# A change to a kernel

A Trainium2 kernel in raw Bass. Each change is traced through the code before it is run; then its result is given, and at the end why.

## The inputs

From the reference program:

~~~python
D_MODEL = 1024
BATCH = 1
SEQ = 1024
DEPTH = 1
DEC_BATCH = 8
DEC_SEQ = 1
PAST_LEN = 2048
PAGE_SIZE = 128
NSA_HEADS = 8
NSA_KV_HEADS = 2
NSA_HPG = NSA_HEADS // NSA_KV_HEADS
HEAD_DIM = 64
CMP_LEN = 32
CMP_STRIDE = 16
CMP_RATIO = CMP_LEN // CMP_STRIDE
CMP_HIDDEN = 256
SEL_BLOCK = 64
SEL_TOPK = 16
WINDOW = 512
Q_BLOCK = 128
SEL_BIG = 1e9
HG_HEADS = 4
HG_DK = 128
HG_DV = 128
HG_CHUNK = 64
REL_BUCKETS = 32
REL_MAX_DIST = 4096
D_FF = ((8 * D_MODEL // 3 + 127) // 128) * 128
CONV_W = 3
DN_ALPHA = (2.0 * DEPTH) ** 0.25
DN_BETA = (8.0 * DEPTH) ** -0.25
LN_EPS = 1e-5
NSA_QW = NSA_HEADS * HEAD_DIM
NSA_KVW = NSA_KV_HEADS * HEAD_DIM
HG_KW = HG_HEADS * HG_DK
HG_VW = HG_HEADS * HG_DV
IN_SIZES = (NSA_QW,) + (NSA_KVW,) * 6 + (3 * NSA_HEADS, HG_KW, HG_KW, HG_VW, HG_VW, 2 * D_MODEL)
D_IN = sum(IN_SIZES)
kernel_name = "nsa_hgrn2_parallel_deepnorm_adaln_step"
~~~

The reference program's inputs, by name, type and shape:

~~~text
x_prompt: float32 [1, 1024, 1024]
x_sample: float32 [8, 1, 1024]
cache_cmp_k: float32 [1, 160, 128, 2, 64]
cache_cmp_v: float32 [1, 160, 128, 2, 64]
cache_sel_k: float32 [1, 160, 128, 2, 64]
cache_sel_v: float32 [1, 160, 128, 2, 64]
cache_win_k: float32 [1, 8, 512, 2, 64]
cache_win_v: float32 [1, 8, 512, 2, 64]
state_hgrn: float32 [1, 8, 4, 128, 128]
state_ffn_conv: float32 [1, 8, 2, 2816]
page_table: int32 [8, 16]
c_prompt: float32 [1, 1024]
c_sample: float32 [8, 1024]
rel_table: float32 [32, 8]
hg_lower_bounds: float32 [2, 512]
w_ada: float32 [1, 1024, 6144]
b_ada: float32 [1, 6144]
w_in: float32 [1, 1024, 5400]
cmp_w1: float32 [1, 2, 2048, 256]
cmp_b1: float32 [1, 2, 256]
cmp_w2: float32 [1, 2, 256, 64]
cmp_b2: float32 [1, 2, 64]
cmp_pe: float32 [1, 2, 32, 64]
w_nsa_o: float32 [1, 512, 1024]
hg_norm_w: float32 [1, 128]
w_hg_o: float32 [1, 512, 1024]
w_out: float32 [1, 1024, 1024]
ln1_g: float32 [1, 1024]
ln1_b: float32 [1, 1024]
w_up: float32 [1, 1024, 2816]
w_gate: float32 [1, 1024, 2816]
conv_w: float32 [1, 3, 2816]
conv_b: float32 [1, 2816]
w_down: float32 [1, 2816, 1024]
ln2_g: float32 [1, 1024]
ln2_b: float32 [1, 1024]
~~~

## The kernel

This version passes the check below. Parts that the changes do not touch are left out, as marked.

~~~python
from contextlib import ExitStack
from collections import namedtuple
import math
import numpy as np
import concourse.bass as bass
from concourse import mybir
ALU = mybir.AluOpType
ACT = mybir.ActivationFunctionType
AX = mybir.AxisListType
F32 = mybir.dt.float32
F32R = mybir.dt.float32r
I32 = mybir.dt.int32
U32 = mybir.dt.uint32
P = 128
# ... lines 15 to 17 left out
NT = L // P
# ... lines 19 to 51 left out
    half = BUCKETS // 2
# ... lines 53 to 88 left out
def build(nc, a, o):
# ... lines 90 to 92 left out
    def sem(name):
        if name in stores:
            return stores[name]
        held.append(nc.alloc_semaphore(name))
        return held[-1]
# ... lines 98 to 101 left out
    def sb(where, name, shape, dt=F32, side=None):
        return where.enter_context(nc.sbuf_tensor(name, shape, dt, side=side))
    with ExitStack() as ctx:
        PS = ctx.enter_context(nc.psum_tensor("PS", [P, 8, 512], F32))
# ... lines 106 to 118 left out
        with ExitStack() as left:
            with ExitStack() as att:
                with ExitStack() as dec:
                    with ExitStack() as h:
# ... lines 123 to 142 left out
                        m["rows"] = sb(dec, "cache_rows", [P, NB], I32, side="right")
# ... lines 144 to 164 left out
                        R, NF = NB * HEADS, PAST // SELB - 2
# ... lines 166 to 212 left out
                small = nc.alloc_sbuf_tensor_at("dec_columns", [P, 4, HH * NB], F32, offset=ada_at)
                m["fd"], m["qd"], m["kd"], m["eend"] = (small[:, x, :].rearrange("p (h b) -> p h b", h=HH) for x in range(4))
                m["hl"] = [m["h_low0"][:, :]] + [m["h_low"][:, k, :] for k in range(1, KD)]
                m["nref"] = nc.alloc_sbuf_tensor_at("minus_middle", [P, HH, NT], F32, offset=low_at + 1024)
                m["E"], m["X"] = at("decays", [P, 3, L], 18592), at("X", [P, 3, L], 30880)
                m["hp"] = {x: sem("hp_" + x) for x in ("diff_done", "exp_done", "mul_done", "mulq_done", "nref_ready")}
                project_hgrn(nc, a, o, m, PS, sem, at, nc.alloc_sbuf_tensor_at("scan_keep", [P, P], F32, offset=low_at))
                m["hl"] = [m["h_low"][:, k, :] for k in range(KD)]
                m["state"] = nc.alloc_sbuf_tensor_at("state", [P, 2, DV], F32, offset=low_at)
                m["mix"] = at("mix", [P, KD, T], 33024)
                m["G1"] = at("merge_gate_1", [P, KD, T], 0)
                assert map0 == low0 + 66048
                m["w_out_raw"], m["w_out_lo"] = at("w_out_raw", [P, KD, D], -66048), at("w_out_lo", [P, KD, D], -66048)
                m["w_out_hi"], m["w_out_hi2"] = at("w_out_hi", [P, 6, D], 0), at("w_out_hi2", [P, 2, D], 66048)
                hgrn_and_merge(nc, a, o, m, PS, sem, at)
            give_back()
            m["w_high"] = [m["w_out_hi"][:, k, :] for k in range(6)] + [m["w_out_hi2"][:, k, :] for k in range(2)]
            m["w_low"] = [m["w_out_lo"][:, k, :] for k in range(KD)]
        m["h2l"] = sb(ctx, "part_lo_2", [P, KD, T], side="right")
        m["h2h"] = sb(ctx, "part_hi_2", [P, KD, T], side="right")
        def low(name, shape, offset, dt=F32):
            return nc.alloc_sbuf_tensor_at(name, shape, dt, offset=low0 + offset)
        m["ff_raw"] = low("w_raw", [P, 3, D], 98976)
        m["ff_wh"], m["ff_wl"] = low("w_ff_hi", [P, 2, KD, P], 111264), low("w_ff_lo", [P, 2, KD, P], 119456)
        m["ff_cw"], m["ff_old"] = low("conv_wT", [P, 4 * FT], 127648), low("oldT", [P, FT, NB, 2], 128000)
        ff = {x: sem("fu_" + x) for x in ("mm_done", "hi_done", "lo_done")}
        ff["raw_in"] = [sem(f"fu_raw_in{i}") for i in range(3)]
        m["ff_sems"] = ff
        output_projection(nc, a, o, m, PS, sem, low)
        ffn(nc, a, o, m, PS, sem, low)
Programs = namedtuple("Programs", ("sync", "gpsimd", "tensor", "scalar", "vector"))
class Count:
    def __init__(self, eng, sem, n=0):
        self.eng, self.sem, self.n = eng, sem, n
    def __call__(self, ins):
        self.n += 1
        ins.then_inc(self.sem, 1)
        return self
    def wait(self):
        self.eng.wait_ge(self.sem, self.n)
    def then(self, ins):
        self(ins)
        self.wait()
LATE = (4, 5, 6, 7, 8, 9, 10, 11)
def modulation_and_norm(nc, a, o, m, PS, sem):
    ident, adaT, hTh, hTl, epsc, cT, bT, gsum = (m[x] for x in ("ident", "adaT", "hTh", "hTl", "epsc", "cT", "bT", "gsum"))
    w_dram = a["w_ada"][0].rearrange("(k p) n -> p k n", p=P)
    consts_in, c_in, x_in = sem("m_consts_in"), sem("m_c_in"), [sem("m_x_in0"), sem("m_x_in1")]
    WR = 3
    w_in = [sem(f"m_w_in{i}") for i in range(WR)]
    silu_done, cT_done, cT_ready, ada_done = sem("m_silu_done"), sem("m_cT_done"), sem("m_cT_ready"), sem("m_ada_done")
    var_ready, std_ready, dve, xn_ready = sem("m_var_ready"), sem("m_std_ready"), sem("m_dve"), sem("m_xn_ready")
    mods_ready, xT_done, hT_act, hT_dve = sem("m_mods_ready"), sem("m_xT_done"), sem("m_hT_act"), sem("m_hT_dve")
    row_read, rowT_done, hi_done, hi_done_dve, lo_pool, lo_dve = (sem("m_" + x) for x in (
        "row_read", "rowT_done", "hi_done", "hi_done_dve", "lo_pool", "lo_dve"))
    early = (0, 2, 1, 3)
    pieces = [(4 * (p // 4 % 2) + p % 4, p // 8) for p in range(16)] + [(None, None)]
    DECODE = 16
    by_act = 6
    hi_dve = (6, 7)
    hi_act = tuple(p for p in range(DECODE + 1) if p not in hi_dve)
    pool_first, pool_then = (0, 1, 2, 3), (8, 9, 10, 11, 12, 13, DECODE)
    dve_first, dve_then = (6, 7, 4, 5), (14, 15)
    weights = m["w_att"]
    with ExitStack() as st:
        def sb(name, shape, dt=F32):
            return st.enter_context(nc.sbuf_tensor(name, shape, dt))
        w = sb("w_ada_sb", [P, WR, KD, 512])
        x = sb("x", [P, NT + 1, D])
        hT = sb("hT", [P, KD, T])
        arow = sb("ada_rows", [P, 2, 512])
        c = sb("c_rows", [NB + 1, D])
        brow = sb("b_ada_rows", [6 * KD, P])
        stats = sb("stats", [P, NT + 1, 2, 6])
        mv = sb("mv", [P, NT + 1, 2])
        sd = sb("sd", [P, NT + 1])
        sc1 = sb("sc1", [P, KD, NB + 1])
        rows = [P] * NT + [NB]
        block = st.enter_context(nc.Block())
        def part(t, p):
            k, half = pieces[p]
            return t[:, :, L:T] if p == DECODE else t[:, k, 512 * half:512 * half + 512]
        def wait_hT(eng, p):
            if p < by_act:
                eng.wait_ge(hT_act, p + 1)
            else:
                eng.wait_ge(hT_dve, p - by_act + 1)
        def lower(eng, p, done):
            if p in hi_dve:
                eng.wait_ge(hi_done_dve, hi_dve.index(p) + 1)
            else:
                eng.wait_ge(hi_done, hi_act.index(p) + 1)
            eng.tensor_tensor(part(hTl, p).bitcast(F32R), part(hT, p), part(hTh, p), ALU.subtract).then_inc(done, 1)
        @block.sync
        def _(sp):
            sp.dma_start(ident[:, :], a["c_ident"][:, :]).then_inc(consts_in, 16)
            sp.dma_start(brow[:, :], a["b_ada"].rearrange("o (t p) -> (o t) p", p=P)).then_inc(consts_in, 16)
            sp.dma_start(gsum[:, :], a["c_groupsum"][:, :]).then_inc(consts_in, 16)
            sp.dma_start(c[0:NB, :], a["c_sample"][:, :]).then_inc(c_in, 16)
            sp.dma_start(c[NB:NB + 1, :], a["c_prompt"][:, :]).then_inc(c_in, 16)
            xs = a["x_prompt"][0].rearrange("(t p) n -> p t n", p=P)
            def block_in(n):
                if n >= WR:
                    sp.wait_ge(ada_done, n - WR + 1)
                sp.dma_start(w[:, n % WR], w_dram[:, :, 512 * early[n]:512 * early[n] + 512]).then_inc(w_in[n % WR], 16)
            sp.dma_start(x[:, 0:4, :], xs[:, 0:4, :]).then_inc(x_in[0], 16)
            block_in(0)
            block_in(1)
            sp.dma_start(x[:, 4:NT, :], xs[:, 4:NT, :]).then_inc(x_in[1], 16)
            sp.dma_start(x[0:NB, NT, :], a["x_sample"][:, 0, :]).then_inc(x_in[1], 16)
            block_in(2)
            block_in(3)
            sp.wait_ge(ada_done, 2)
            att_dram = a["w_in"][0].rearrange("(k p) n -> p k n", p=P)
            for u in range(2):
                z0 = (Z_KC, Z_KS)[u]
                for s in range(2):
                    weights.room(sp, 2 * u + s)
                    sp.dma_start(weights.raw[:, s, :, 0:2 * GD], att_dram[:, 4 * s:4 * s + 4, z0:z0 + 2 * GD]).then_inc(weights.raw_in[s], 16)
        @block.tensor
        def _(pe):
            pe.wait_ge(consts_in, 48)
            pe.transpose(PS[:, 1, 0:6 * KD], brow[:, :], ident[0:6 * KD, 0:6 * KD])
            pe.wait_ge(silu_done, 1)
            for k in range(KD):
                last = pe.transpose(PS[:, 1, 64 + 9 * k:64 + 9 * k + 9], c[:, P * k:P * k + P], ident[0:NB + 1, 0:NB + 1])
            last.then_inc(cT_done, 1)
            pe.wait_ge(cT_ready, 2)
            def rows_of(n):
                pe.wait_ge(w_in[n % WR], 16 * (n // WR + 1))
                if n >= 2:
                    pe.wait_ge(row_read, n - 1)
                for half in range(2):
                    for q in range(4):
                        k = 4 * half + q
                        last = pe.matmul(PS[32 * q:32 * q + 32, 6 + n % 2, :], cT[:, k, :], w[:, n % WR, k, :], start=half == 0, stop=half == 1)
                last.then_inc(ada_done, 1)
            def rows_back(n):
                pe.wait_ge(row_read, n + 1)
                for j in range(4):
                    at = 9 * (4 * (n % 2) + j)
                    last = pe.matmul(PS[:, n // 2, at:at + 9], arow[:, n % 2, P * j:P * j + P], gsum[:, :], start=True, stop=True)
                last.then_inc(rowT_done, 1)
            def x_transposed(p):
                k, half = pieces[p]
                pe.wait_ge(xn_ready, NT if half else 4)
                if p >= 4:
                    wait_hT(pe, p - 4)
                for q in range(4):
                    last = pe.transpose(PS[:, 2 + p % 4, P * q:P * q + P], x[:, 4 * half + q, P * k:P * k + P], ident[:, :])
                last.then_inc(xT_done, 1)
            for n in range(2):
                rows_of(n)
                rows_back(n)
            for p in range(4):
                x_transposed(p)
            rows_of(2)
            rows_back(2)
            for p in range(4, 8):
                x_transposed(p)
            rows_of(3)
            rows_back(3)
            for p in range(8, 12):
                x_transposed(p)
            pe.wait_ge(mods_ready, 2)
            def decode_transposed():
                pe.wait_ge(xn_ready, NT + 1)
                for k in range(KD):
                    last = pe.transpose(PS[:, 0, NB * k:NB * k + NB], x[0:NB, NT, P * k:P * k + P], ident[0:NB, 0:NB])
                last.then_inc(xT_done, 1)
            pe.wait_ge(lo_pool, len(pool_first))
            pe.wait_ge(lo_dve, len(dve_first))
            weights.ready(pe, 0)
            for e in range(FIRST):
                if e == 3:
                    wait_hT(pe, 12)
                product(pe, PS[:, EVENT_BANK[e], 0:2 * GD], of_h(m, P * e, P), of_w(weights, 0, 0, 2 * GD), KD).then_inc(m["pa_mm"], 1)
                if e == 0:
                    for p in range(12, 16):
                        x_transposed(p)
                    decode_transposed()
        @block.scalar
        def _(act):
            act.wait_ge(c_in, 32)
            act.activation(c[:, :], c[:, :], ACT.Silu).then_inc(silu_done, 1)
            act.wait_ge(var_ready, 1)
            act.activation(sd[:, 0:4], mv[:, 0:4, 1], ACT.Sqrt, bias=epsc[:, :]).then_inc(std_ready, 1)
            def second_roots():
                act.wait_ge(var_ready, 2)
                act.activation(sd[:, 4:NT], mv[:, 4:NT, 1], ACT.Sqrt, bias=epsc[:, :]).then_inc(std_ready, 1)
                act.activation(sd[0:NB, NT:NT + 1], mv[0:NB, NT, 1:2], ACT.Sqrt, bias=epsc[0:NB, :]).then_inc(std_ready, 1)
            def row_copy(n):
                act.wait_ge(ada_done, n + 1)
                if n >= 2:
                    act.wait_ge(rowT_done, n - 1)
                act.activation(arow[:, n % 2, :], PS[:, 6 + n % 2, :], ACT.Copy).then_inc(row_read, 1)
            def high(p):
                wait_hT(act, p)
                act.activation(part(hTh, p).bitcast(F32R), part(hT, p), ACT.Copy).then_inc(hi_done, 1)
            def high_weights(s):
                act.wait_ge(weights.raw_in[s], 16)
                act.wait_ge(ada_done, 3)
                act.activation(r32(weights.hi[:, 0, 4 * s:4 * s + 4, 0:2 * GD]), weights.raw[:, s, :, 0:2 * GD], ACT.Copy)\
                    .then_inc(weights.hi_done, 1)
            row_copy(0)
            row_copy(1)
            act.wait_ge(mods_ready, 1)
            def modulate(p):
                k = pieces[p][0]
                act.wait_ge(xT_done, p + 1)
                act.activation(part(hT, p), PS[:, 2 + p % 4, :], ACT.Identity, bias=adaT[:, k, NB:NB + 1], scale=sc1[:, k, NB:NB + 1])\
                    .then_inc(hT_act, 1)
            for p in range(4):
                modulate(p)
                high(p)
            second_roots()
            row_copy(2)
            row_copy(3)
            high_weights(0)
            high_weights(1)
            act.wait_ge(mods_ready, 2)
            modulate(4)
            modulate(5)
            for p in hi_act[4:]:
                high(p)
        @block.vector
        def _(v):
            own = Count(v, dve)
            own(v.memset(epsc[:, :], EPS))
            own.then(v.memset(cT[:, :, :], 0.0))
            v.wait_ge(cT_done, 1)
            v.tensor_copy(bT[:, :], PS[:, 1, 0:6 * KD]).then_inc(cT_ready, 1)
            v.tensor_copy(cT[:, :, 0:NB + 1], PS[:, 1, 64:64 + 9 * KD].rearrange("p (k n) -> p k n", n=9)).then_inc(cT_ready, 1)
            def normalized(x_part, mine):
                v.wait_ge(x_in[x_part], 16 * (x_part + 1))
                for t in mine:
                    for hf in range(2):
                        own(v.bn_stats(stats[0:rows[t], t, hf, :], x[0:rows[t], t, 512 * hf:512 * hf + 512]))
                own.wait()
                for t in mine:
                    last = v.bn_aggr(mv[0:rows[t], t, :], stats[0:rows[t], t, :, :])
                last.then_inc(var_ready, 1)
                if x_part == 0:
                    v.wait_ge(std_ready, 1)
                    own.then(v.reciprocal(sd[:, 0:4], sd[:, 0:4]))
                else:
                    v.wait_ge(std_ready, 3)
                    own(v.reciprocal(sd[:, 4:NT], sd[:, 4:NT]))
                    own.then(v.reciprocal(sd[0:NB, NT:NT + 1], sd[0:NB, NT:NT + 1]))
                for t in mine:
                    r = rows[t]
                    v.tensor_scalar(x[0:r, t, :], x[0:r, t, :], mv[0:r, t, 0:1], sd[0:r, t:t + 1],
                                    ALU.subtract, ALU.mult).then_inc(xn_ready, 1)
            def mods(pair):
                v.wait_ge(rowT_done, 2 * pair + 2)
                for q, t0 in enumerate((4 * pair, KD + 4 * pair)):
                    own(v.tensor_tensor(adaT[:, t0:t0 + 4, :], PS[:, pair, 36 * q:36 * q + 36].rearrange("p (t n) -> p t n", n=9),
                                        bT[:, t0:t0 + 4, None].to_broadcast([P, 4, 9]), ALU.add))
                own.wait()
                v.tensor_scalar(sc1[:, 4 * pair:4 * pair + 4, :], adaT[:, KD + 4 * pair:KD + 4 * pair + 4, :], 1.0, None, ALU.add)\
                    .then_inc(mods_ready, 1)
                v.wait_ge(mods_ready, pair + 1)
            def modulate(p):
                k = pieces[p][0]
                v.wait_ge(xT_done, p + 1)
                v.tensor_scalar(part(hT, p), PS[:, 2 + p % 4, :], sc1[:, k, NB:NB + 1], adaT[:, k, NB:NB + 1],
                                ALU.mult, ALU.add).then_inc(hT_dve, 1)
            normalized(0, range(4))
            mods(0)
            normalized(1, range(4, NT + 1))
            mods(1)
            for p in hi_dve:
                modulate(p)
            for n, p in enumerate(hi_dve):
                v.wait_ge(hT_dve, n + 1)
                v.tensor_copy(part(hTh, p).bitcast(F32R), part(hT, p)).then_inc(hi_done_dve, 1)
            for p in dve_first:
                lower(v, p, lo_dve)
            for p in range(8, 12):
                modulate(p)
            for p in range(12, 16):
                modulate(p)
            v.wait_ge(xT_done, 17)
            d = part(hT, DECODE)
            own.then(v.tensor_tensor(d, PS[:, 0, 0:NB * KD].rearrange("p (k n) -> p k n", n=NB), sc1[:, :, 0:NB], ALU.mult))
            v.tensor_tensor(d, d, adaT[:, 0:KD, 0:NB], ALU.add).then_inc(hT_dve, 1)
            for p in dve_then:
                lower(v, p, lo_dve)
        @block.gpsimd
        def _(pool):
            for p in pool_first:
                lower(pool, p, lo_pool)
            weights.low(pool, 0, 16, 2 * GD)
            for p in pool_then:
                lower(pool, p, lo_pool)
EVENT_BANK = (6, 7, 1, 2, 3, 4, 5, 0)
FIRST = 4
def r32(ap):
    return ap.bitcast(F32R)
class SplitWeights:
    def __init__(self, nc, st, sem, name, width, placed=None):
        if placed is None:
            self.raw = st.enter_context(nc.sbuf_tensor(name + "_raw", [P, 2, 4, width], F32))
            self.hi = st.enter_context(nc.sbuf_tensor(name + "_hi", [P, 2, KD, width], F32))
            self.lo = st.enter_context(nc.sbuf_tensor(name + "_lo", [P, 2, KD, width], F32))
        else:
            self.raw = placed[0]
            self.hi, self.lo = (placed[1][:, :, x, :, :] for x in range(2))
        self.raw_in = [sem(name + "_raw_in0"), sem(name + "_raw_in1")]
        self.hi_done, self.lo_done = sem(name + "_hi_done"), sem(name + "_lo_done")
    def room(self, sp, half):
        if half >= 2:
            sp.wait_ge(self.lo_done, half - 1)
    def high(self, act, u, landed, free=None, cols=256):
        if free is not None:
            act.wait_ge(*free)
        for s in range(2):
            act.wait_ge(self.raw_in[s], landed)
            act.activation(r32(self.hi[:, u % 2, 4 * s:4 * s + 4, 0:cols]), self.raw[:, s, :, 0:cols], ACT.Copy).then_inc(self.hi_done, 1)
    def low(self, pool, u, landed, cols=256):
        for s in range(2):
            pool.wait_ge(self.hi_done, 2 * u + s + 1)
            pool.wait_ge(self.raw_in[s], landed)
            k = slice(4 * s, 4 * s + 4)
            pool.tensor_tensor(r32(self.lo[:, u % 2, k, 0:cols]), self.raw[:, s, :, 0:cols], self.hi[:, u % 2, k, 0:cols],
                               ALU.subtract).then_inc(self.lo_done, 1)
    def ready(self, pe, u):
        pe.wait_ge(self.lo_done, 2 * u + 2)
def product(pe, out, left, right, tiles):
    for k in range(tiles):
        (lh, ll), (rh, rl) = left(k), right(k)
        for i, (x, y) in enumerate(((lh, rh), (lh, rl), (ll, rh))):
            last = pe.matmul(out, r32(x), r32(y), start=k + i == 0, stop=k == tiles - 1 and i == 2)
    return last
def products(pe, PS, events, weights, mm_done, even_read, odd_read, h_in=()):
    unit = -1
    for e, (u, left, right, rows, cols) in enumerate(events):
# ... lines 550 to 562 left out
def project_attention(nc, a, o, m, PS, sem):
# ... lines 564 to 571 left out
    with ExitStack() as st:
# ... lines 573 to 670 left out
        def read(eng, e, done):
# ... lines 672 to 674 left out
            if eng is nc.scalar:
                ins = eng.activation(dst[e], src, ACT.Copy, scale=1.0 if e < KVQ else QSCALE)
# ... lines 677 to 682 left out
        def _(act):
            weights.high(act, 1, landed(1))
            for u in range(len(units)):
# ... lines 686 to 688 left out
                if u + 2 < len(units):
                    weights.high(act, u + 2, landed(u + 2), (mm_done, ends[u]), units[u + 2][1])
# ... lines 691 to 719 left out
                    v.tensor_scalar(m["rows"][:, :], spare(e, P, 0, NB), 8.0, cpart[:, 0:1], ALU.mult, ALU.add).then_inc(idx_ready, 1)
# ... lines 721 to 728 left out
def compress_and_decode(nc, a, o, m, PS, sem):
    ident, kcT, vc, kcTp, vcp, Qz, Qd, qT, rowsI, kv, ksT, kwT, bg, cp, da = (m[x] for x in (
        "ident", "kcT", "vc", "kcTp", "vcp", "Qz", "Qd", "qT", "rows", "kv", "ksT", "kwT", "bg", "cp", "da"))
    R, NF, B_CMP = NB * HEADS, PAST // SELB - 2, PAST + WIN
# ... lines 733 to 739 left out
    for which in range(2):
        for pr in (None,) + tuple(range(NB // 2)):
            mine = []
            for b in ((None,) if pr is None else (2 * pr, 2 * pr + 1)):
                mine.append(len(items))
                items.append((len(units), len(mine) - 1, None if b is None else len(loads), group))
# ... lines 746 to 748 left out
            units.append((which, pr, tuple(mine)))
# ... lines 750 to 763 left out
    with ExitStack() as st:
# ... lines 765 to 772 left out
        (blkmap, same, seqof, seqofT, headof, earlier, S, Z, SW, imp_ok, x3, mn, sm, coef, gd, PcT, imp, I, rank, smask, xn) = (da[x] for x in (
            "blkmap", "samegroup", "seqof", "seqof_t", "headof", "earlier", "S_sel", "first_scores", "S_win", "is_normal", "x3", "mins_dec",
            "sums_dec", "coef_dec", "gates_dec", "PcT", "imp", "imp_group", "rank_gt", "smask", "xn_dec"))
# ... lines 776 to 851 left out
        def transposes(pe, it):
# ... lines 853 to 862 left out
            for q in range(4):
                G = base + q
# ... lines 865 to 870 left out
        def _(pe):
# ... lines 872 to 885 left out
            def layer1(u):
                which, pr, mine = units[u]
# ... lines 888 to 891 left out
                pe.wait_ge(d1_done, mine[-1] + 1)
                pe.wait_ge(d2_done, mine[-1] + 1)
# ... lines 894 to 912 left out
            def layer2(u):
                which, pr, mine = units[u]
# ... lines 915 to 992 left out
        def read_chunks(eng, odd, done):
            for k, (u, i, n, base) in enumerate(items):
# ... lines 995 to 1007 left out
                for half in range(2):
                    G = base + 2 * half + odd
# ... lines 1010 to 1028 left out
        def _(act):
            def gelu(u):
                which = units[u][0]
                nb, c, nc_ = shape(u)
                for hh in range(2):
# ... lines 1034 to 1045 left out
                    act.activation(H[:, u % 2, hh, 0:2 * nb * nc_], H[:, u % 2, hh, 0:2 * nb * nc_], ACT.Gelu_apprx_tanh,
                                   bias=hb[:, which, hh:hh + 1]).then_inc(gelu_done, 1)
# ... lines 1048 to 1053 left out
            for k in read_keys(act, 0, even_read):
                if k == 1:
                    act.wait_ge(mins, 1)
                    act.activation(SC, SC, ACT.Exp, bias=mn[:, 0:1], scale=-1.0, accum_out=sm[:, 0:1]).then_inc(exps, 1)
            decode.scalar(act)
        @block.vector
        def _(v):
# ... lines 1061 to 1093 left out
            def out(u):
                which, pr, mine = units[u]
# ... lines 1096 to 1160 left out
            mine = I[:, 1:NF + 1].unsqueeze(2).to_broadcast([R, NF, NF])
            other = I[:, 1:NF + 1].unsqueeze(1).to_broadcast([R, NF, NF])
            for k in read_keys(v, 1, odd_read):
# ... lines 1164 to 1170 left out
                if k == 5:
# ... lines 1172 to 1174 left out
                    own.then(v.tensor_tensor(rank[:, :, :], other, mine, ALU.is_equal))
                    own.then(v.tensor_tensor(early, rank[:, :, :], early, ALU.mult))
                    own.then(v.tensor_tensor(rank[:, :, :], other, mine, ALU.is_gt))
# ... lines 1178 to 1185 left out
def decode_attention(nc, a, o, m, PS, sem):
    ident, kv, vc, Qz, rowsI, oT, da, cp = (m[x] for x in ("ident", "kv", "vc", "Qz", "rows", "oT", "da", "cp"))
    R = NB * HEADS
# ... lines 1189 to 1209 left out
    (KwT, vw, seqof, S, Z, SW, x3, mn, sm, coef, gd, smask, PT, PTw, PcgT, XnT, xn, oR) = (da[x] for x in (
         "KwT", "vw_raw", "seqof", "S_sel", "first_scores", "S_win", "x3", "mins_dec", "sums_dec", "coef_dec", "gates_dec", "smask",
         "PT_dec", "PTw_dec", "PcgT", "XnT", "xn_dec", "o_rows_dec"))
# ... lines 1213 to 1302 left out
    def scalar(act):
        def exponential(i):
            t = (None, S[:, :], SW[:, :])[i]
            act.wait_ge(mins, i + 1)
            act.activation(t, t, ACT.Exp, bias=mn[:, i:i + 1], scale=-1.0, accum_out=sm[:, i:i + 1]).then_inc(exps, 1)
# ... lines 1308 to 1367 left out
def prompt_attention(nc, a, o, m, PS, sem):
# ... lines 1369 to 1379 left out
    for n, (j, i) in enumerate(steps):
# ... lines 1381 to 1383 left out
        for g in range(KV):
            mine = tiles(i)
            of[n, g] = range(len(groups), len(groups) + (len(mine) + 3) // 4)
            groups += [(q, mine[q:q + 4]) for q in range(0, len(mine), 4)]
# ... lines 1388 to 1394 left out
    w_in, w_high, w_low = (sem("pt_w_" + x) for x in ("in", "high", "low"))
    toep_in, h_in = [sem("pt_toep_in0"), sem("pt_toep_in1")], sem("pt_h_in")
    with ExitStack() as st:
        def sb(name, shape, dt=F32):
            return st.enter_context(nc.sbuf_tensor(name, shape, dt))
# ... lines 1400 to 1407 left out
        S = sb("scores", [P, 2, KV, SW])
# ... lines 1409 to 1453 left out
        def _(pe):
# ... lines 1455 to 1497 left out
            def coefficient_columns(n):
                G = spread_at[n]
# ... lines 1500 to 1505 left out
            def values(n):
                i = steps[n][1]
                G = of[n, 1].stop
# ... lines 1509 to 1512 left out
                mine = tiles(i)
                for k, (kind, key) in enumerate(mine):
                    for g in range(KV):
# ... lines 1516 to 1519 left out
                        last = pe.matmul(PS[c, 7, P * x:P * x + P], v, PT[:, n % 2, g, P * k:P * k + P],
                                         start=k == 0 or mine[k - 1][0] != kind, stop=k == len(mine) - 1 or mine[k + 1][0] != kind)
# ... lines 1522 to 1538 left out
        def copy_groups(eng, n, g, odd, done):
            for G in of[n, g]:
                if G % 2 != odd:
                    continue
                at, mine = groups[G]
# ... lines 1544 to 1546 left out
                copy(eng, PT[:, n % 2, g, P * at:P * (at + len(mine))], PS[:, 4 + G % 3, 0:P * len(mine)]).then_inc(done, 1)
        def copy_columns(eng, n, odd, done):
            G = spread_at[n]
# ... lines 1550 to 1555 left out
        def _(act):
            def exponential(n, g, x, c, cols):
                act.activation(S[:, n % 2, g, c:c + cols], S[:, n % 2, g, c:c + cols], ACT.Exp, bias=mn[:, n % 2, x, g:g + 1],
                               scale=-1.0, accum_out=sm[:, n % 2, x, g:g + 1]).then_inc(exp_done, 1)
# ... lines 1560 to 1588 left out
        def _(v):
# ... lines 1590 to 1593 left out
            def score(n, g, x, src, bias, c, cols):
                return v.tensor_tensor_reduce(S[:, n % 2, g, c:c + cols], src, bias, 1.0, 0.1 * BIG, ALU.add, ALU.min, mn[:, n % 2, x, g:g + 1])
# ... lines 1596 to 1625 left out
            def outputs(n):
                v.wait_ge(pv_done, n + 1)
                G = spread_at[n]
# ... lines 1629 to 1653 left out
def project_hgrn(nc, a, o, m, PS, sem, at, keep):
# ... lines 1655 to 1661 left out
    with ExitStack() as st:
# ... lines 1663 to 1737 left out
        def _(act):
            weights.high(act, 0, 16, None, P)
            act.wait_ge(lb_ready, 2)
            act.activation(lbT[:, :], lbT[:, :], ACT.Exp).then_inc(lb_exp, 1)
            weights.high(act, 1, 32)
            for u in range(len(units)):
# ... lines 1744 to 1752 left out
                if 1 <= u and u + 2 < len(units):
                    weights.high(act, u + 1, 16 * (u + 2), (mm_done, ends[u]))
# ... lines 1755 to 1846 left out
def first_decays(act, E, lf, nref, h, slot=0):
    for c in range(NT):
        k, q, middle = P * c, P * c + 64, P * c + 63
        act.activation(E[:, slot, k:k + 64], lf[:, h, k:k + 64], ACT.Exp, bias=lf[:, h, middle:middle + 1], scale=-1.0)
        last = act.activation(E[:, slot, q:q + 64], lf[:, h, q:q + 64], ACT.Exp, bias=nref[:, h, c:c + 1])
    return last
def hgrn_and_merge(nc, a, o, m, PS, sem, at):
    ident, iv, ss, qh, kk, lf, fd, qd, kd, eend, S, epsc, ohT = (m[x] for x in (
        "ident", "iv", "ss", "qh", "kk", "lf", "fd", "qd", "kd", "eend", "state", "epsc", "ohT"))
# ... lines 1856 to 1874 left out
    with ExitStack() as st:
# ... lines 1876 to 1965 left out
        def _(pool):
# ... lines 1967 to 1987 left out
            def out_low(n):
# ... lines 1989 to 1991 left out
                high = wo_hi[:, k, :] if k < 6 else wo_hi2[:, k - 6, :]
                pool.tensor_tensor(r32(wo_lo[:, k, :]), wo_raw[:, k, :], high, ALU.subtract).then_inc(wo_low, 1)
# ... lines 1994 to 2137 left out
        def _(act):
# ... lines 2139 to 2146 left out
            def exponential(J):
# ... lines 2148 to 2152 left out
                elif w == 8:
                    products_done(act, J - 3)
                    for c in range(NT):
                        n, end = P * c, P * c + P - 1
                        last = act.activation(E[:, J % 3, n:n + P], lf[:, h, n:n + P], ACT.Exp, bias=lf[:, h, end:end + 1], scale=-1.0)
# ... lines 2158 to 2164 left out
            for J in range(9 * (HH + 1)):
# ... lines 2166 to 2179 left out
                if J == jobs - 3:
                    weights.high(act, 0, landed(0))
            weights.high(act, 1, landed(1), (job_done, jobs))
            act.wait_ge(o_read, NT * HH)
            act.activation(ss[:, 0:HH * NT], ss[:, 0:HH * NT], ACT.Sqrt, bias=epsc[:, :], scale=1.0 / DV).then_inc(sd_done, 1)
# ... lines 2185 to 2191 left out
            for e, (u, j, n) in enumerate(gates):
# ... lines 2193 to 2198 left out
                if e % 6 == 5 and u + 2 < NU:
                    weights.high(act, u + 2, landed(u + 2), (gate_done, 6 * (u + 1)))
                if e == oT_after:
# ... lines 2202 to 2209 left out
                    act.activation(ss[0:NB, HH * NT:], ss[0:NB, HH * NT:], ACT.Sqrt, bias=epsc[0:NB, :], scale=1.0 / DV).then_inc(sd_dec, 1)
                if e >= LAST and (e - LAST) % 2:
                    split((e - LAST) // 2)
            def out_high(n):
# ... lines 2214 to 2219 left out
                high = wo_hi[:, k, :] if k < 6 else wo_hi2[:, k - 6, :]
                act.activation(r32(high), wo_raw[:, k, :], ACT.Copy).then_inc(wo_high, 1)
            for u in range(NG, NU - 2):
                weights.high(act, u + 2, landed(u + 2), (mm_done, 12 * (u - NG + 1)))
# ... lines 2224 to 2344 left out
def output_projection(nc, a, o, m, PS, sem, low):
# ... lines 2346 to 2356 left out
    mine = KD // 2
    DEC, LASTS = seq.index(NT), len(seq) - 1
    rows = [P if t < NT else NB for t in seq]
    DQ = D // 4
    LO, HI = slice(0, 512), slice(512, D)
    with ExitStack() as st:
# ... lines 2363 to 2372 left out
        mv = low("mv1", [P, 2, 2], 141184)
        sd = low("sd1", [P, 2], 141216)
# ... lines 2375 to 2421 left out
        def _(pe):
# ... lines 2423 to 2445 left out
                    pe.transpose(PS[:, 4, 0:4 * FT], cwR[:, :], ident[0:4 * FT, 0:4 * FT])
                for f in range(FT // 2 * part, FT // 2 * part + FT // 2):
                    last = pe.transpose(PS[:, 5, 2 * NB * f:2 * NB * f + 2 * NB], old[:, P * f:P * f + P], ident[0:2 * NB, 0:2 * NB])
                if part:
                    last.then_inc(k_mm, 1)
            def decode_rows(s):
                pe.wait_ge(xd_ready, 1)
                for k in range(KD):
                    for i, w_ in enumerate((w_high, w_low)):
                        for q in range(4):
                            last = pe.matmul(PS[32 * q:32 * q + NB, pair(s), 0:DQ], xd[:, k, :], w_[k][:, DQ * q:DQ * q + DQ],
                                             start=k + i == 0, stop=k == KD - 1 and i == 1)
                return last
            def transpose(s):
                r = rows[s]
                pe.wait_ge(norm2_done, s + 1)
                if s >= 2:
                    pe.wait_ge(h2_done, s - 1)
                    if s - 2 == LASTS:
                        pe.wait_ge(h2_half, 1)
                for k in range(KD):
                    out = PS[:, 4 + pair(s) + k // 4, P * (k % 4):P * (k % 4) + r] if s != DEC else PS[:, 4 + pair(s), NB * k:NB * k + NB]
                    last = pe.transpose(out, z[0:r, P * k:P * k + P], ident[0:r, 0:r])
                last.then_inc(tr_done, 1)
            def first_feed(kind, n):
                if n == 0:
                    pe.wait_ge(ff["lo_done"], kind + 1)
                pe.wait_ge(h2_lo, (4, 7)[n])
                for k in range(KD):
                    hc = slice(T // 3 * n, T // 3 * n + T // 3)
                    for i, (wt, ht) in enumerate(((wgh, h2h), (wgh, h2l), (wgl, h2h))):
                        last = pe.matmul(PS[:, 2 * n + kind, 0:T // 3], r32(wt[:, kind, k, :]), r32(ht[:, k, hc]), start=k + i == 0, stop=k == KD - 1 and i == 2)
                last.then_inc(ff["mm_done"], 1)
            for s in range(len(seq)):
                if s >= 2:
                    pe.wait_ge(res_done, s - 1)
                if s == DEC:
                    decode_rows(s).then_inc(mm_done, 1)
                    constants(1)
                    continue
                quarter_rows(s, 0)
                quarter_rows(s, 1)
                if s == 0:
                    gate_row()
                quarter_rows(s, 2)
                if s == 0:
                    constants(0)
                if s == 2:
                    pe.wait_ge(gb_read, 1)
                if s == 3:
                    pe.wait_ge(k_read, 2)
                if s >= 2:
                    transpose(s - 2)
                quarter_rows(s, 3).then_inc(mm_done, 1)
            pe.wait_ge(res_done, LASTS)
            first_feed(0, 0)
            transpose(LASTS - 1)
            pe.wait_ge(res_done, LASTS + 1)
            first_feed(1, 0)
            first_feed(0, 1)
            transpose(LASTS)
            first_feed(1, 1)
        @block.scalar
        def _(act):
            def split_high(s, k):
                act.activation(h2h[:, k, cols(s)].bitcast(F32R), mix[:, k, cols(s)], ACT.Copy).then_inc(mix_hi, 1)
            def deviation(s, sd_, mv_, stat, std):
                r, b = rows[s], s % 2
                act.wait_ge(stat, s + 1)
                act.activation(sd_[0:r, b:b + 1], mv_[0:r, b, 1:2], ACT.Sqrt, bias=epsc[0:r, :]).then_inc(std, 1)
            def modulate(s):
                act.wait_ge(tr_done, s + 1)
                if s >= 2:
                    act.wait_ge(h2_lo, s - 1)
                for k in range(KD if s < LASTS else mine):
                    ins = act.activation(h2[:, s % 2, k, :], PS[:, 4 + pair(s) + k // 4, P * (k % 4):P * (k % 4) + P], ACT.Identity,
                                         bias=adaT[:, 3 * KD + k, NB:NB + 1], scale=scf[:, k, NB:NB + 1])
                ins.then_inc(h2_done, 1)
            def high(s):
                act.wait_ge(h2_done, s + 1)
                if s == LASTS:
                    act.wait_ge(h2_half, 1)
                full, hi, lo = modulated(s)
                act.activation(hi.bitcast(F32R), full, ACT.Copy).then_inc(h2_hi, 1)
            def feed_high(kind):
                act.wait_ge(ff["raw_in"][kind], 16)
                act.activation(r32(wgh[:, kind, :, :]), raw[:, kind, :].rearrange("p (k n) -> p k n", k=KD), ACT.Copy).then_inc(ff["hi_done"], 1)
            split_high(0, slice(0, 4))
            split_high(0, slice(4, 8))
            for s in range(2, len(seq)):
                split_high(s, slice(0, KD))
            for s in range(len(seq)):
                if s == LASTS:
                    deviation(s - 1, sdb, mvb, stat2_done, std2_done)
                    modulate(s - 2)
                    deviation(s, sd, mv, stat_done, std_done)
                    high(s - 2)
                    continue
                deviation(s, sd, mv, stat_done, std_done)
                if s >= 2 and s - 2 != DEC:
                    modulate(s - 2)
                if s >= 1:
                    deviation(s - 1, sdb, mvb, stat2_done, std2_done)
                if s >= 2:
                    high(s - 2)
                if s in (2, 3):
                    feed_high(s - 2)
            modulate(LASTS - 1)
            deviation(LASTS, sdb, mvb, stat2_done, std2_done)
            high(LASTS - 1)
            modulate(LASTS)
            high(LASTS)
        @block.gpsimd
# ... lines 2559 to 2584 left out
        def _(v):
# ... lines 2586 to 2618 left out
            def residual_norm(s):
# ... lines 2620 to 2632 left out
                statistics(yt, st6[0:r, b], mv[0:r, b], stat_done)
                normalize(yt, yt, mv[0:r, b], sd[0:r, b:b + 1], std_done, s + 1).then_inc(norm_done, 1)
# ... lines 2635 to 2666 left out
            for k in range(mine, KD):
# ... lines 2668 to 2674 left out
def ffn(nc, a, o, m, PS, sem, low):
# ... lines 2676 to 2692 left out
    rows = [slice(0, P)] * NT + [slice(64, 64 + NB)]
# ... lines 2694 to 2717 left out
    before = [("up", 0, 0), ("gate", 0, 0), ("up", 0, 1), ("gate", 0, 1)]
# ... lines 2719 to 2724 left out
    with ExitStack() as st:
        def sb(name, shape, dt=F32):
            return st.enter_context(nc.sbuf_tensor(name, shape, dt))
# ... lines 2728 to 2734 left out
        mv, sd, nb = low("mv3", [P, 2, 2], 98848), low("sd3", [P, 2], 98880), low("minus_mean", [P, 2], 98912)
# ... lines 2736 to 2891 left out
        def _(act):
            def high(kind, f):
                n = unit[kind, f]
                if kind == "down":
                    act.wait_ge(w_scaled, f + 1)
                    if f >= GRP:
                        down_done(act, group_of[f - GRP])
                    act.activation(r(wdh[:, f % GRP, :]), wds[:, :], ACT.Copy).then_inc(hi_done, 1)
                else:
                    act.wait_ge(raw_in[n % RAW], 16 * (n // RAW + 1))
                    if f:
                        act.wait_ge(mm_done, at[kind, f - 1, 2] + 1)
                    act.activation(r(wgh[:, int(kind == "gate"), :, :]), raw[:, n % RAW, :].rearrange("p (k n) -> p k n", k=KD),
                                   ACT.Copy).then_inc(hi_done, 1)
            for f in range(FT):
                if f + 1 < FT:
                    high("up", f + 1)
# ... lines 2909 to 2919 left out
                if f + 1 < FT:
                    high("gate", f + 1)
# ... lines 2922 to 2926 left out
                high("down", f)
# ... lines 2928 to 2930 left out
            for n, t in enumerate(tiles):
                q, b = rows[t], n % 2
                act.wait_ge(stat_done, n + 1)
                act.activation(sd[q, b:b + 1], mv[q, b, 1:2], ACT.Sqrt, bias=epsc[q, :]).then_inc(std_done, 1)
                act.wait_ge(rec_done, n + 1)
                act.activation(y[q, t, :], y[q, t, :], ACT.Identity, bias=nb[q, b:b + 1], scale=sd[q, b:b + 1]).then_inc(norm_done, 1)
# ... lines 2937 to 2982 left out
        def _(v):
# ... lines 2984 to 3053 left out
            def normalize(n, t):
                q, b = rows[t], n % 2
                mv_, sd_, nb_ = mv[q, b], sd[q, b:b + 1], nb[q, b:b + 1]
# ... lines 3057 to 3113 left out
~~~

## The check

Each version is built for the chip and then run in the instruction-level simulator with its race detector on. The run must end, and the outputs must be finite and agree with the reference within bounds. A version can fail by a data race, a semaphore race, a deadlock, NaN or inf, wrong values, a read of memory that it has not written, or a refusal by the build. The simulator fills memory that was never written with NaN and refuses most reads of bytes that still belong to an earlier tile.

## Change 1, to the kernel above

~~~diff
--- before.py
+++ after.py
@@ -262,6 +262,7 @@
     w_in = [sem(f"m_w_in{i}") for i in range(WR)]
     silu_done, cT_done, cT_ready, ada_done = sem("m_silu_done"), sem("m_cT_done"), sem("m_cT_ready"), sem("m_ada_done")
     var_ready, std_ready, dve, xn_ready = sem("m_var_ready"), sem("m_std_ready"), sem("m_dve"), sem("m_xn_ready")
+    rstd_ready, xn_act = sem("m_rstd_ready"), sem("m_xn_act")
     mods_ready, xT_done, hT_act, hT_dve = sem("m_mods_ready"), sem("m_xT_done"), sem("m_hT_act"), sem("m_hT_dve")
     row_read, rowT_done, hi_done, hi_done_dve, lo_pool, lo_dve = (sem("m_" + x) for x in (
         "row_read", "rowT_done", "hi_done", "hi_done_dve", "lo_pool", "lo_dve"))
@@ -286,6 +287,7 @@
         stats = sb("stats", [P, NT + 1, 2, 6])
         mv = sb("mv", [P, NT + 1, 2])
         sd = sb("sd", [P, NT + 1])
+        shift = sb("norm_shift", [P, NT + 1])
         sc1 = sb("sc1", [P, KD, NB + 1])
         rows = [P] * NT + [NB]
         block = st.enter_context(nc.Block())
@@ -318,10 +320,10 @@
             sp.dma_start(x[:, 0:4, :], xs[:, 0:4, :]).then_inc(x_in[0], 16)
             block_in(0)
             block_in(1)
+            block_in(2)
+            block_in(3)
             sp.dma_start(x[:, 4:NT, :], xs[:, 4:NT, :]).then_inc(x_in[1], 16)
             sp.dma_start(x[0:NB, NT, :], a["x_sample"][:, 0, :]).then_inc(x_in[1], 16)
-            block_in(2)
-            block_in(3)
             sp.wait_ge(ada_done, 2)
             att_dram = a["w_in"][0].rearrange("(k p) n -> p k n", p=P)
             for u in range(2):
@@ -355,7 +357,10 @@
                 last.then_inc(rowT_done, 1)
             def x_transposed(p):
                 k, half = pieces[p]
-                pe.wait_ge(xn_ready, NT if half else 4)
+                if half:
+                    pe.wait_ge(xn_act, NT - 4)
+                else:
+                    pe.wait_ge(xn_ready, 4)
                 if p >= 4:
                     wait_hT(pe, p - 4)
                 for q in range(4):
@@ -372,11 +377,9 @@
                 x_transposed(p)
             rows_of(3)
             rows_back(3)
-            for p in range(8, 12):
-                x_transposed(p)
             pe.wait_ge(mods_ready, 2)
             def decode_transposed():
-                pe.wait_ge(xn_ready, NT + 1)
+                pe.wait_ge(xn_act, NT - 3)
                 for k in range(KD):
                     last = pe.transpose(PS[:, 0, NB * k:NB * k + NB], x[0:NB, NT, P * k:P * k + P], ident[0:NB, 0:NB])
                 last.then_inc(xT_done, 1)
@@ -384,12 +387,11 @@
             pe.wait_ge(lo_dve, len(dve_first))
             weights.ready(pe, 0)
             for e in range(FIRST):
-                if e == 3:
-                    wait_hT(pe, 12)
                 product(pe, PS[:, EVENT_BANK[e], 0:2 * GD], of_h(m, P * e, P), of_w(weights, 0, 0, 2 * GD), KD).then_inc(m["pa_mm"], 1)
-                if e == 0:
-                    for p in range(12, 16):
+                if e in (1, 2):
+                    for p in range(4 + 4 * e, 8 + 4 * e):
                         x_transposed(p)
+                if e == 2:
                     decode_transposed()
         @block.scalar
         def _(act):
@@ -425,7 +427,6 @@
             for p in range(4):
                 modulate(p)
                 high(p)
-            second_roots()
             row_copy(2)
             row_copy(3)
             high_weights(0)
@@ -433,7 +434,15 @@
             act.wait_ge(mods_ready, 2)
             modulate(4)
             modulate(5)
-            for p in hi_act[4:]:
+            high(4)
+            high(5)
+            second_roots()
+            for t in range(4, NT + 1):
+                if t == 4:
+                    act.wait_ge(rstd_ready, 1)
+                r = rows[t]
+                act.activation(x[0:r, t, :], x[0:r, t, :], ACT.Identity, bias=shift[0:r, t:t + 1], scale=sd[0:r, t:t + 1]).then_inc(xn_act, 1)
+            for p in hi_act[6:]:
                 high(p)
         @block.vector
         def _(v):
@@ -459,6 +468,10 @@
                     v.wait_ge(std_ready, 3)
                     own(v.reciprocal(sd[:, 4:NT], sd[:, 4:NT]))
                     own.then(v.reciprocal(sd[0:NB, NT:NT + 1], sd[0:NB, NT:NT + 1]))
+                    for t in mine:
+                        last = v.scalar_tensor_tensor(shift[0:rows[t], t:t + 1], mv[0:rows[t], t, 0:1], -1.0, sd[0:rows[t], t:t + 1], ALU.mult, ALU.mult)
+                    last.then_inc(rstd_ready, 1)
+                    return
                 for t in mine:
                     r = rows[t]
                     v.tensor_scalar(x[0:r, t, :], x[0:r, t, :], mv[0:r, t, 0:1], sd[0:r, t:t + 1],
@@ -479,7 +492,6 @@
                                 ALU.mult, ALU.add).then_inc(hT_dve, 1)
             normalized(0, range(4))
             mods(0)
-            normalized(1, range(4, NT + 1))
             mods(1)
             for p in hi_dve:
                 modulate(p)
@@ -488,9 +500,8 @@
                 v.tensor_copy(part(hTh, p).bitcast(F32R), part(hT, p)).then_inc(hi_done_dve, 1)
             for p in dve_first:
                 lower(v, p, lo_dve)
-            for p in range(8, 12):
-                modulate(p)
-            for p in range(12, 16):
+            normalized(1, range(4, NT + 1))
+            for p in range(8, 16):
                 modulate(p)
             v.wait_ge(xT_done, 17)
             d = part(hT, DECODE)
~~~

### Trace

1. The hunks, in the diff's order.
- Semaphores `rstd_ready` and `xn_act` are added.
- SBUF tensor `norm_shift` [128, 9] fp32 is added, 36 bytes per partition.
- Sync: `block_in(2)` and `block_in(3)` move ahead of the second `x` loads.
- Tensor: `x_transposed` waits on `xn_act` 4 for half 1 and on `xn_ready` 4 for half 0.
- Tensor: pieces 8 to 11 leave the place before `mods_ready`. `decode_transposed` waits on `xn_act` 5.
- Tensor: `if e == 3: wait_hT(pe, 12)` is gone. Pieces 8-11 follow product 1, pieces 12-15 and decode follow product 2.
- Scalar: `second_roots` comes later, new ACTIVATEs normalize `x[:, 4..8]`, and high order is 4, 5, then `hi_act[6:]`.
- Vector: `normalized(1)` writes `shift` and returns, and it moves after the `dve_first` lowers. Modulates 8 to 15 follow.

2. Could the load order block? `block_in(2)` waits for nothing since n < 3. `block_in(3)` waits `ada_done` 1, which `rows_of(0)` gives from `w_in[0]`, `cT_ready` and the constants. All of those loads are issued earlier. The second `x` loads then follow, and DVE waits `x_in[1]` at 32, the full sum of its two DMAs. Slot 0 is rewritten only after matmuls of n=0 complete. This order does not block.

3. Do the PE, ACT and DVE queues form a cycle? ACT: high(0..3), `row_copy(2)`, `row_copy(3)`, weights, then modulate(4) and (5), needing `xT_done` 5 and 6. PE gives these after `rows_back(2)`. Its `wait_hT` for p-4 = 0..3 is met by `hT_act` 1..4. DVE `mods(1)` needs `rowT_done` 4, from `rows_back(3)`, whose `row_read` 4 comes from `row_copy(3)`. DVE modulate(6) and (7) need `xT_done` 7 and 8, already given. Lowers of 4 and 5 need `hi_done` 5 and 6, from high(4) and high(5), now placed before `second_roots`. DVE then reaches `normalized(1)` and raises `var_ready` to 2, and ACT gives `std_ready` 3 in all. No cycle up to here.

4. Second half: DVE takes reciprocals and `own.then` waits for them, so the `scalar_tensor_tensor` ops read finished `sd`. They write `shift[0:128, 4..7]` and `shift[0:8, 8]`. Only the last raises `rstd_ready`. Does the single increment cover the earlier four? The skill page "PSUM — Partial Sum Buffer" calls the VectorE queue strict FIFO and says engine-attached updates fire on completion, so the last one of the in-order stream carries it. ACT reads each shift row range only where it was written. All operands are SBUF fp32 with start partition 0, legal on VectorE and ScalarE.

5. Are the values the same? `shift = (mean * -1) * rstd`, and the ACTIVATE gives `x*rstd - mean*rstd`, equal to the former subtract and multiply up to rounding. In place over `x`, its earlier readers are bn_stats, waited for by `own.wait()` before bn_aggr, and `var_ready` 2 precedes the roots. PE readers wait `xn_act` 4 for t=4..7 and 5 for t=8. These match NT = 8, since t runs over 4..8.

6. High bookkeeping: `hi_act` is 0..5 then 8..16. The calls are 0-3, 4, 5, then `hi_act[6:]` = 8..16. Indices keep the same count, so `lower` waits still match. DVE `hT_dve` order is 6, 7, 8..15, decode, giving counts 1..11. `wait_hT(p)` uses p-5, so that also matches.

7. PE tail by hand. Product 0 writes bank 6 after `row_read` 4, and product 1 bank 7. The operands for columns 0..511 are pieces 0..7. Pool lowered 0-3 and DVE lowered 6, 7, 4, 5, both waited for. Product 2 writes bank 1, whose last reader is `mods(1)`, covered by `mods_ready` 2. Pieces 8..11 go to banks 2..5, with waits for hT of 4..7: `hT_act` 5, 6 and `hT_dve` 1, 2. Pieces 12..15 go to banks 2..5 again, with waits `hT_dve` 3, 4, 5, 6. Decode writes bank 0, last read by `mods(0)`, covered through `mods_ready`.

8. Product 3: `EVENT_BANK[3]` is 2, so it writes `PS[:, 2, 0:2 * GD]`. Who last used bank 2? `x_transposed(12)`, since 2 + 12 % 4 = 2, and its reader is DVE `modulate(12)`, `v.tensor_scalar(part(hT, p), PS[:, 2 + p % 4, :], ...)`, which raises `hT_dve` to 7. Does any wait ahead of product 3 require 7? The highest is in `x_transposed(15)`: `wait_hT(pe, 11)`, i.e. `hT_dve` 6. After it come only `xn_act` 5, raised by ACT before and independent of modulate(12), then eight small decode transposes, then product 3 with no wait. `ready` and the lower waits were taken before product 0. The deleted `wait_hT(pe, 12)` was exactly the count 7 that guarded this.

9. Could timing or a transitive path close it? DVE `modulate(12)` needs `xT_done` 13, and starts after modulate(11), the very op that releases PE's piece 15. PE then has four transposes and eight 8-column ones before writing bank 2, while DVE reads 512 columns from it. Nothing in modulate(12) feeds PE. The pair is unordered, and the write begins a group with `start` true, which overwrites piece 12's transposed data if the read is late. The Trainium skill's PSUM page also makes TensorE write against VectorE access in one bank and quadrant a collision, whatever the addresses.

10. Remaining places: `decode_transposed` raises `xT_done` to 17, and DVE waits 17 after modulates 8..15, so the decode columns are fine. Two more semaphores and 36 bytes are small growth; the totals cannot be formed from the printed lines.

11. Weighing: deadlock, values and the shift handoff close. The bank 2 write of product 3 against the DVE read of piece 12 is unordered in every schedule, and would be reported before any value comparison. The forecast is a data race in PSUM bank 2.

Verdict before the run: it fails with a data race (chance of passing: 4 in 100).

### Result

The version failed with a data race.

~~~text
PsumBankConflict: PSUM bank conflict (core 0): PE WRITE(PS) and the earlier DVE READ(PS) both use PSUM bank 2, partitions 0-31, and nothing orders them: the earlier instruction is DVE instruction #62 and engine PE is only synchronized with DVE instructions through #61.
Prior Instruction I-514 : DVE TensorScalarPtr wait:S[m_xT_done]>=13 out=[dt.float32@hT_set+4640:[[8256, 128], [1, 512]]] in=[dt.float32@PS_set+1024:[[4096, 128], [1, 512]], dt.float32@sc1_set+44:[[72, 128], [1, 1]], dt.float32@adaT_set+44:[[432, 128], [1, 1]]] op0=AluOpType.mult reverse0=False op1=AluOpType.add reverse1=False apply_transpose=False is_tensor_scalar_addr=False is_scalar_tensor_tensor=False is_tensor_tensor_scan=False negate_second_output=False  update:S[m_hT_dve]++1
Current Instruction I-323 :  PE Matmult out=[dt.float32@PS_set+1024:[[4096, 128], [1, 256]]] in=[dt.float32r@w_att_parts_50_set:[[8960, 128], [1, 256]], dt.float32r@h_hi_1_set+384:[[8256, 128], [1, 128]]] start_tensor_calc=True stop_tensor_calc=False tile_size=(128, 128) tile_position=(0, 0) 
~~~

## Trying a fix

Step 8 found this: DVE #62, waiting `m_xT_done` >= 13 and writing `hT` offset 4640, is `modulate(12)`; I-323, with `h_hi` offset 384, is product 3. PE knows DVE only through #61. A repair can restore `hT_dve` 7 ahead of product 3.

~~~diff
--- before.py
+++ after.py
@@ -388,4 +388,6 @@
             weights.ready(pe, 0)
             for e in range(FIRST):
+                if e == 3:
+                    wait_hT(pe, 12)
                 product(pe, PS[:, EVENT_BANK[e], 0:2 * GD], of_h(m, P * e, P), of_w(weights, 0, 0, 2 * GD), KD).then_inc(m["pa_mm"], 1)
                 if e in (1, 2):
~~~

`wait_hT(pe, 12)` asks for `hT_dve` 7, and DVE raises it in the order 6, 7, 8 to 12, so the seventh is `modulate(12)`. That op needs only `xT_done` 13, given before product 3, so no cycle arises. Products 0 to 2 use banks 6, 7 and 1, whose readers are already waited for. No count or space changes. The remaining risk is a fault in later blocks, whose left-out lines cannot be checked. Chance of passing: 93 in 100.

The patched version passed the check.

The run passes with the one wait restored, which cures the fault and keeps the ACT normalization, the new load order and the late transposes; the patched version was not run on a chip. Only product 3's overlap with `modulate(12)` is given up.

## Why change 1 failed

A TensorE write into a PSUM bank has to be ordered after an earlier VectorE read of the same partitions' quadrant in that bank, here by `if e == 3: wait_hT(pe, 12)` until the change deleted it. The rule comes from the message. The Trainium skill's PSUM page says that two such accesses to one bank and quadrant at the same time raise PSUM_COLLISION and that a colliding read mostly gets wrong data, so a run on a chip could go wrong too; none was made.

The trace in hindsight. The forecast was right. Step 8 decided it, by comparing the count that `modulate(12)` raises with the highest that PE had waited for, and step 9 rightly tested for a path through the transposes and found none. The first run stopped at this conflict, so it said nothing of what came after. The patched version ran to the end with the change's ACT normalization, high order and load order in place: the absence of a cycle in step 3, the values of step 5 and the counts of step 6 agree with that pass, though no run tested any of these hunks alone. The space doubt in step 10 rested on left-out lines, and the first result already settled that the build completed.

To carry over. When transposes or products are reordered over shared PSUM banks or a wait is deleted, list for each bank the semaphore count that its last reader on another engine raises, and compare it with the highest count of that semaphore that the next writer has waited for, directly or through another engine's waits.
